# A change to a kernel

A Trainium2 kernel in Tile. Each change is traced through the code before it is run; then its result is given, and at the end why.

## The inputs

From the reference program:

~~~python
D_MODEL = 1024
BATCH = 1
SEQ = 1024
DEPTH = 2
GRID_W = 64
CTX_LEN = 256
MIX_W = D_MODEL
GROUP_W = MIX_W // 4
D_FF = 4 * D_MODEL
N_ADA = 6
EPS = 1e-6
GN_EPS = 64e-5
CHUNK = 64
S5_P = 16
S5_G = GROUP_W // S5_P
S5_N = 64
RW_HEAD = 64
RW_HEADS = GROUP_W // RW_HEAD
RW_W_RANK = 32
RW_A_RANK = 32
RW_G_RANK = 64
RW_COLS = 3 * GROUP_W + RW_W_RANK + RW_A_RANK + RW_G_RANK
RW_SPLITS = (GROUP_W, 2 * GROUP_W, 3 * GROUP_W, 3 * GROUP_W + RW_W_RANK, 3 * GROUP_W + RW_W_RANK + RW_A_RANK)
RET_HEADS = 4
RET_DK = GROUP_W // RET_HEADS
RET_DV = GROUP_W // RET_HEADS
ROPE_BASE = 10000.0
GLA_HEADS = 4
GLA_DK = 32
GLA_DV = GROUP_W // GLA_HEADS
GLA_QK = GLA_HEADS * GLA_DK
GLA_RANK = 16
GLA_TAU = 16.0
GLA_COLS = 2 * GLA_QK + 2 * GROUP_W + GLA_RANK
GLA_SPLITS = (GLA_QK, 2 * GLA_QK, 2 * GLA_QK + GROUP_W, 2 * GLA_QK + 2 * GROUP_W)
IN_TOTAL = GROUP_W + RW_COLS + 4 * GROUP_W + GLA_COLS
kernel_name = 'hybrid_s5_rwkv7_retnet_gla_dit'
~~~

The reference program's inputs, by name, type and shape:

~~~text
x: float32 [1, 1024, 1024]
c: float32 [1, 1024]
ctx: float32 [1, 256, 1024]
c_ctx: float32 [1024]
ada_w: float32 [2, 1024, 6144]
ada_b: float32 [2, 6144]
norm1_g: float32 [2, 1024]
norm2_g: float32 [2, 1024]
w_in: float32 [2, 1024, 2960]
w_out: float32 [2, 1024, 1024]
s5_lam_re: float32 [2, 2, 16, 64]
s5_lam_im: float32 [2, 2, 16, 64]
s5_log_dt: float32 [2, 2, 16]
s5_b_re: float32 [2, 2, 16, 64, 16]
s5_b_im: float32 [2, 2, 16, 64, 16]
s5_c_re: float32 [2, 2, 16, 16, 64]
s5_c_im: float32 [2, 2, 16, 16, 64]
s5_d: float32 [2, 256]
s5_glu_w: float32 [2, 256, 256]
s5_glu_b: float32 [2, 256]
rw_mu: float32 [2, 896]
rw_w0: float32 [2, 2, 256]
rw_w_up: float32 [2, 2, 32, 256]
rw_a0: float32 [2, 2, 256]
rw_a_up: float32 [2, 2, 32, 256]
rw_g_up: float32 [2, 64, 256]
rw_k_k: float32 [2, 256]
rw_k_a: float32 [2, 256]
rw_r_k: float32 [2, 4, 64]
rw_ln_g: float32 [2, 256]
rw_ln_b: float32 [2, 256]
ret_decay_logit: float32 [2, 2, 4]
ret_ln_g: float32 [2, 256]
gla_a_up: float32 [2, 2, 16, 128]
gla_a_b: float32 [2, 2, 128]
gla_ln_g: float32 [2, 256]
mlp_w1: float32 [2, 1024, 4096]
mlp_w2: float32 [2, 4096, 1024]
final_g: float32 [1024]
~~~

## The kernel

This version passes the check below. Parts that the changes do not touch are left out, as marked.

~~~python
import math
from contextlib import ExitStack
import numpy as np
import concourse.bass as bass
from concourse import mybir
F32 = mybir.dt.float32
F32R = mybir.dt.float32r
I32 = mybir.dt.int32
AF = mybir.ActivationFunctionType
OP = mybir.AluOpType
AX = mybir.AxisListType
PS = bass.MemoryType.PSUM
# ... lines 13 to 15 left out
T = SEQ + CTX
# ... lines 17 to 19 left out
NCH = T // 128
C0 = math.exp(-0.5)
def _consts():
# ... lines 23 to 33 left out
    c["bo2"] = h2
# ... lines 35 to 45 left out
    c["rwb"] = np.concatenate([be, bo], 1)
    c["rwm"] = np.concatenate([inc * be, strict * be, strict * bo, inc * bo,
# ... lines 48 to 50 left out
    c["rst64"] = r
# ... lines 52 to 55 left out
    c["yi0"] = y.reshape(128, 256)
# ... lines 57 to 82 left out
_CO = {}
_o = 0
for _n in _CN:
    _CO[_n] = (_o, _C[_n].shape[1])
# ... lines 87 to 140 left out
class K:
    def __init__(self, ctx, tc, I):
        self.ctx, self.tc, self.nc, self.I = ctx, tc, tc.nc, I
        self.n = 0
        self.pe = Pe(self.nc.tensor)
    def pool(self, name, bufs=1, space=None):
        kw = dict(space=space) if space is not None else {}
        return self.ctx.enter_context(self.tc.tile_pool(name=name, bufs=bufs, **kw))
    def setup(self):
# ... lines 150 to 152 left out
        self.consts(self.const, ("ident", "bones", "ones", "sgn"))
# ... lines 154 to 157 left out
    def consts(self, pool, names):
        for n in names:
            o, w = _CO[n]
            x = pool.tile([128, w], F32, name=f"c_{n}")
            self.nc.sync.dma_start(x, self.I["consts"][:, o:o + w])
            self.c[n] = x
# ... lines 164 to 166 left out
    def rsqrt(self, y, x, t, eps, scale=1.0, eng=None):
        nc = self.nc
        v = eng or nc.vector
# ... lines 170 to 178 left out
def rw_mix(k, j, z, zm, mu, omu, lat_only=False):
# ... lines 180 to 184 left out
    def parts(lo, hi):
        p = lo
        while p < hi:
# ... lines 188 to 216 left out
def rw_store(k, st, sm, omu, zrw, j, zt):
# ... lines 218 to 230 left out
        yield
        for c0, c1 in ((0, 512), (512, 1024), (1024, 1280)):
            ps = k.ps()
            k.pe.matmul(ps[:, :c1 - c0], k.c["bones"], sq[:, c0:c1], start=True, stop=True)
            x = st.tile([128, 512], F32, name="kkx", bufs=1)
            t = st.tile([128, 512], F32, name="kkt", bufs=1)
            x, t, y = x[:, :c1 - c0], t[:, :c1 - c0], sq[:, c0:c1]
            V.tensor_scalar(x, ps[:, :c1 - c0], 1e-12, None, op0=OP.add)
            A.activation(t, x, AF.Ln)
            A.activation(y, t, AF.Exp, scale=-0.5)
            V.tensor_tensor(t, y, y, op=OP.mult)
            V.tensor_tensor(t, t, x, op=OP.mult)
            V.tensor_scalar(t, t, -0.5, 1.5, op0=OP.mult, op1=OP.add)
            V.tensor_tensor(y, y, t, op=OP.mult)
            G.tensor_tensor(kk[:, c0:c1], kk[:, c0:c1], y, op=OP.mult)
        S.dma_start(zrw[:, 2 + ti], kk)
    elif j < 6:
        S.dma_start(zrw[:, 9 + ti], zm)
        d4, s4 = (z.rearrange("p (n c t) -> p n c t", c=2, t=64) for z in (zrw[:, ti], zm))
        S.dma_start(d4[:, :, 0], s4[:, :, 1])
        S.dma_start(d4[:, :, 1], s4[:, :, 0])
        vr = st.tile([128, T], F32, name="kk", bufs=1)
        c3 = lambda z: z.rearrange("p (n t) -> p n t", t=64)
        G.tensor_copy(c3(vr), c3(zm)[:, :, ::-1])
        S.dma_start(zrw[:, 11 + ti], vr)
    else:
        A.activation(zm[0:32], zm[0:32], AF.Tanh)
        A.activation(zm[64:128], zm[64:128], AF.Tanh, scale=0.5)
# ... lines 259 to 265 stand in the diff
        self.w = work
        self.need_ctx = need_ctx
        self.out = out
    def setup(self):
        k, nc, w = self.k, self.k.nc, self.w
        k.consts(w, ("rwm", "rwb", "rst64", "bo2", "yi0"))
        sm = self.sm
        t = lambda n, s, **kw: w.tile(s, F32, name=f"rw_{n}", **kw)
        self.w0h = t("w0h", [128, 4])
        nc.vector.tensor_scalar(self.w0h, sm["w0"], 0.5, None, op0=OP.mult)
        self.a0h = t("a0h", [128, 4])
        nc.vector.tensor_scalar(self.a0h, sm["a0"], 0.5, None, op0=OP.mult)
        self.kah = t("kah", [128, 2])
        nc.vector.tensor_scalar(self.kah, sm["ka"], 0.5, None, op0=OP.mult)
        self.RH = {}
        for d in range(2):
            for e in range(2):
                x = t(f"RH{d}{e}", [128, 4, 64])
                self.RH[d, e] = x
                nc.gpsimd.memset(x, 0.0)
# ... lines 286 to 292 stand in the diff
                nc.gpsimd.memset(x, 0.0)
                l.append(x)
        self.dY = k.dram.tile([NCH, 128, 256], F32, name="rw_dY", bufs=1)
        self.seen = set()
        self.nu = 0
    def unit1(self, p, d, pr):
        k, nc, w = self.k, self.k.nc, self.w
        V, A, G, PE = nc.vector, nc.scalar, nc.gpsimd, k.pe
        t = lambda n, s, bufs=2: w.tile(s, F32, name=f"rw_{n}", bufs=bufs)
# ... lines 302 to 308 stand in the diff
            nc.sync.dma_start(zin[:, 2:9], self.zrw[:, 2:9, tok])
            nc.sync.dma_start(zin[:, 0:2], self.zrw[:, 11:13, tok])
        vs, kk, r, kf, lo = zin[:, 0:2], zin[:, 2:4], zin[:, 4:6], zin[:, 6:8], zin[:, 8]
        def rev(ap):
            return ap[..., ::-1] if d else ap
        def v4(ap):
            return ap.rearrange("p a (c t) -> p a c t", c=2)
        pw, pa = k.ps(), k.ps()
        for ti in range(2):
            cs = slice(d * 256 + ti * 128, d * 256 + ti * 128 + 128)
            PE.matmul(pw[:, ti * 128:ti * 128 + 128], self.wup[0:32, cs], lo[0:32], start=True, stop=True)
            PE.matmul(pa[:, ti * 128:ti * 128 + 128], self.wup[32:64, cs], lo[32:64], start=True, stop=True)
# ... lines 321 to 327 stand in the diff
        ta = t("ta", [128, 2, 128])
        for ti in range(2):
            c = d * 2 + ti
            A.activation(rev(l1[:, ti]), pw[:, ti * 128:ti * 128 + 128], AF.Tanh, bias=self.w0h[:, c:c + 1], scale=0.5)
            A.activation(rev(ta[:, ti]), pa[:, ti * 128:ti * 128 + 128], AF.Tanh, bias=self.a0h[:, c:c + 1], scale=0.5)
        V.tensor_scalar(l1, l1, 1.0, None, op0=OP.add)
        cs = t("cs", [128, 2, 128])
        f = lambda x: x.rearrange("p a t -> p (a t)")
        V.tensor_tensor_scan(f(cs), k.c["rst64"], f(l1), 0.0, op0=OP.mult, op1=OP.add)
        V.tensor_tensor(l1, cs, l1, op=OP.subtract)
        kap = -0.5 * C0
        ec = t("ec", [128, 2, 128])
        A.activation(ec, cs, AF.Exp, scale=kap)
        A.activation(l1, l1, AF.Exp, scale=kap)
        A.activation(cs, cs, AF.Exp, scale=-kap)
        kt, kkt = rev(kf), rev(kk)
        ar = t("ar", [128, 2, 4, 64])
        V.tensor_tensor(ar[:, :, 1:3, :], v4(kkt), v4(l1), op=OP.mult)
        if d == 0:
            V.tensor_tensor(ar[:, :, 0::3, :], v4(r), v4(ec), op=OP.mult)
        else:
            V.tensor_tensor(ar[:, :, 3::-3, :], v4(r), v4(ec[..., ::-1]), op=OP.mult)
        bk = t("bk", [128, 2, 4, 64])
        V.scalar_tensor_tensor(l1, ta, 1.0, kkt, op0=OP.add, op1=OP.mult)
        for ti in range(2):
            V.tensor_scalar(ta[:, ti], ta[:, ti], -1.0, self.kah[:, ti:ti + 1], op0=OP.add, op1=OP.mult)
        V.scalar_tensor_tensor(ta, ta, 1.0, kt, op0=OP.add, op1=OP.mult)
        V.tensor_tensor(bk[:, :, 0::3, :], v4(l1), v4(cs), op=OP.mult)
        V.tensor_tensor(bk[:, :, 1:3, :], v4(ta), v4(cs), op=OP.mult)
        ec = v4(ec)
# ... lines 358 to 364 stand in the diff
                G.tensor_copy(u["dc"][o, hp::2], ec[s, :, c, 63])
                A.copy(u["rr"][o, hp::2], ar[s, :, x, :])
        yield
# ... lines 368 to 378 stand in the diff
        for e in range(2):
            for ti in range(2):
                for hp in range(2):
                    s = slice(hp * 64, hp * 64 + 64)
                    PE.matmul(pss[hp][:, (e * 2 + ti) * 128:(e * 2 + ti) * 128 + 128],
                              bk[s, ti, 2 * e:2 * e + 2, :], ar[s, ti, 2 * e:2 * e + 2, :], start=True, stop=True)
        for hp in range(2):
            for e, (T_, lo_) in enumerate(((TE, 64), (TO, 0))):
                m = k.c["rwm"][:, (2 * d + e) * 128:(2 * d + e) * 128 + 128]
                V.tensor_tensor(T_[:, hp::2, lo_:lo_ + 128],
                                pss[hp][:, e * 256:e * 256 + 256].rearrange("p (a x) -> p a x", a=2),
                                bc(m[:, None, :], [128, 2, 128]), op=OP.mult)
        for e in range(2):
            for ti in range(2):
                PE.transpose(ph[:, e * 256 + ti * 128:e * 256 + ti * 128 + 128], hat[:, ti, e], k.ident)
        A.activation(TE[:, :, 0:64], ph[:, 0:256].rearrange("p (h x) -> p h x", h=4), AF.Copy,
                     scale=k.c["rwb"][:, 0:1])
        A.activation(TO[:, :, 128:192], ph[:, 256:512].rearrange("p (h x) -> p h x", h=4), AF.Copy,
                     scale=k.c["rwb"][:, 1:2])
        yield
        pak, pak2 = k.ps(), k.ps()
        for h in range(4):
            PE.matmul(pak[0:64, h * 64:h * 64 + 64], TE[64:128, h, 128:192], VT[64:128, h], start=True, stop=True)
            PE.matmul(pak2[64:128, h * 64:h * 64 + 64], TO[0:64, h, 0:64], VT[0:64, h], start=True, stop=True)
        V.tensor_copy(R[0:64, :, 0, :], pak[0:64, 0:256].rearrange("p (h x) -> p h x", h=4))
        A.copy(R[64:128, :, 0, :], pak2[64:128, 0:256].rearrange("p (h x) -> p h x", h=4))
        pr["us"].append(u)
        yield
    def inv(self, pr):
        k, nc, w = self.k, self.k.nc, self.w
        S = k.dram.tile([8, 4, 32, 32], F32, name="rw_S", bufs=2)
        for b in range(4):
            T_, lo = (pr["TE"], 128) if b < 2 else (pr["TO"], 0)
            c = lo + 32 * (b % 2)
            nc.sync.dma_start(S[:, b].rearrange("x s t -> s x t"),
                              T_[32 * b:32 * b + 32].rearrange("p n h c -> p (n h) c")[:, :, c:c + 32])
        B = w.tile([128, 32, 32], F32, name="rw_B", bufs=1)
        src = S.rearrange("x b s t -> (x b) (s t)")
        nc.sync.dma_start(B.rearrange("p s t -> p (s t)"), src[None].to_broadcast([4, 32, 1024]))
        Yv = w.tile([128, 8, 32], F32, name="rw_Yv", bufs=1)
        tmp = w.tile([128, 256], F32, name="rw_tmp", bufs=1)
        eng = nc.gpsimd
        eng.tensor_copy(Yv.rearrange("p i t -> p (i t)"), k.c["yi0"])
        for s in range(31):
            n, m = 31 - s, s // 4 + 1
            o = tmp[:, 0:m * n].rearrange("p (i t) -> p i t", i=m)
            eng.tensor_tensor(o, bc(Yv[:, 0:m, s:s + 1], [128, m, n]), bc(B[:, s:s + 1, s + 1:32], [128, m, n]), op=OP.mult)
            eng.tensor_tensor(Yv[:, 0:m, s + 1:32], Yv[:, 0:m, s + 1:32], o, op=OP.add)
# ... lines 427 to 433 stand in the diff
            u["DT"] = DT[:, 4 * u["d"]:4 * u["d"] + 4]
    def unit2(self, u, act):
        k, nc, w = self.k, self.k.nc, self.w
        V, A, G, PE = nc.vector, nc.scalar, nc.gpsimd, k.pe
        t = lambda n, s, bufs=2: w.tile(s, F32, name=f"rw_{n}", bufs=bufs)
        TE, TO, R, DT, VT, rr_, dc = (u[x] for x in ("TE", "TO", "R", "DT", "VT", "rr", "dc"))
        AO, EL = self.AO[u["n"] % 2], self.EL[u["n"] % 2]
        A.copy(EL[64:128, 0, :, 0:64], VT[64:128])
        A.copy(EL[0:64, 1, :, 64:128], VT[0:64])
        A.copy(AO[0:32, :, 32:64], TE[0:32, :, 160:192])
        A.copy(AO[64:96, :, 96:128], TO[64:96, :, 32:64])
        Rf = R.rearrange("p h a x -> p h (a x)")
        p1 = k.ps()
        for h in range(4):
            PE.matmul(p1[:, h * 128:h * 128 + 128], DT[:, h], Rf[:, h], start=True, stop=True)
        z1 = t("z1", [128, 4, 128], 1)
        A.copy(z1, p1.rearrange("p (h x) -> p h x", h=4))
        yield
        p2 = k.ps()
        for h in range(4):
            PE.matmul(p2[:, h * 128:h * 128 + 128], AO[:, h], z1[:, h], start=True, stop=True)
        V.tensor_tensor(Rf, Rf, p2.rearrange("p (h x) -> p h x", h=4), op=OP.add)
        yield
        p3 = k.ps()
        for h in range(4):
            PE.matmul(p3[:, h * 128:h * 128 + 128], DT[:, h], Rf[:, h], start=True, stop=True)
        p34 = p3.rearrange("p (h a x) -> p h a x", h=4, a=2)
        A.copy(EL[0:64, 0].rearrange("p h (a x) -> p h a x", a=2), p34[0:64])
        V.tensor_copy(EL[64:128, 1].rearrange("p h (a x) -> p h a x", a=2)[:, :, ::-1, :], p34[64:128])
        yield
        pe, po = k.ps(), k.ps()
        ES = t("ES", [128, 2, 4, 128], 2)
        for h in range(4):
            PE.matmul(pe[:, h * 128:h * 128 + 128], EL[:, 0, h], TE[:, h, 0:128], start=True, stop=True)
        for h in range(4):
            PE.matmul(po[:, h * 128:h * 128 + 128], EL[:, 1, h], TO[:, h, 64:192], start=True, stop=True)
        pe4 = pe.rearrange("p (h x) -> p h x", h=4)
        po4 = po.rearrange("p (h x) -> p h x", h=4)
        for e, p4, s, c in ((0, pe4, slice(64, 128), 64), (1, po4, slice(0, 64), 0)):
            cd, cr = slice(64 - c, 128 - c), slice(c, c + 64)
            for h in range(4):
                V.scalar_tensor_tensor(ES[s, e, h, cd], k.ident[s, c:c + 64], dc[s, h:h + 1], p4[s, h, cd], op0=OP.mult, op1=OP.add)
            V.tensor_tensor(ES[s, e, :, cr], p4[s, :, cr], rr_[s], op=OP.add)
        A.copy(ES[0:64, 0], pe4[0:64])
        A.copy(ES[64:128, 1], po4[64:128])
        u["ES"] = ES
        yield
# ... lines 481 to 491 left out
                PE.matmul(py[:, h * 64:h * 64 + 64], ES[:, e, h], RHi[:, h], start=True, stop=True)
            y3 = py[:, 0:256].rearrange("p (h v) -> p h v", h=4)
            st = slice(0, 64) if e == 0 else slice(64, 128)
            ys = slice(64, 128) if e == 0 else slice(0, 64)
            yt = slice(0, 64) if e == d else slice(64, 128)
            V.tensor_copy(RHn[st], y3[st])
            if need:
                A.copy(Y[yt], py[ys, 0:256])
            yield
        if need:
            if p in self.seen:
                act.append([self.finish(p, Y), 0])
            else:
                nc.sync.dma_start(self.dY[p], Y)
                self.seen.add(p)
    def finish(self, p, Y):
        k, nc, w = self.k, self.k.nc, self.w
        V, A, G, PE = nc.vector, nc.scalar, nc.gpsimd, k.pe
        t = lambda n, s, bufs=1: w.tile(s, F32, name=f"rw_{n}", bufs=bufs)
        fin = t("fin", [128, 7, 128])
        nc.sync.dma_start(fin, self.zrw[:, 4:11, p * 128:p * 128 + 128])
        Y2 = t("Y2", [128, 256], 2)
        nc.sync.dma_start(Y2, self.dY[p])
        r, kf, lo, v = fin[:, 0:2], fin[:, 2:4], fin[:, 4], fin[:, 5:7]
        for ti in range(2):
            V.scalar_tensor_tensor(r[:, ti], r[:, ti], self.sm["rk"][:, ti:ti + 1], kf[:, ti], op0=OP.mult, op1=OP.mult)
        V.tensor_tensor(Y, Y, Y2, op=OP.add)
        y = Y.rearrange("p (h v) -> p h v", h=4)
        m = t("gm", [128, 4])
        V.tensor_reduce(m, y, axis=AX.X, op=OP.add)
        V.tensor_scalar(m, m, 1.0 / 64, None, op0=OP.mult)
        V.tensor_tensor(y, y, bc(m[:, :, None], [128, 4, 64]), op=OP.subtract)
        q = t("gq", [128, 4, 64])
        A.activation(q, y, AF.Square)
        s, rs, tt = t("gs", [128, 4]), t("grs", [128, 4]), t("gtt", [128, 4])
        V.tensor_reduce(s, q, axis=AX.X, op=OP.add)
        V.tensor_scalar(s, s, 1.0 / 64, 64e-5, op0=OP.mult, op1=OP.add)
        rsqrt_small(k, rs, s, tt)
        V.tensor_tensor(y, y, bc(rs[:, :, None], [128, 4, 64]), op=OP.mult)
        G.tensor_tensor(y, y, self.lng.rearrange("p (h v) -> p h v", h=4), op=OP.mult)
        G.tensor_tensor(y, y, self.lnb.rearrange("p (h v) -> p h v", h=4), op=OP.add)
        yield 1
        pb, pg = k.ps(), k.ps()
        for ti in range(2):
            PE.transpose(pb[:, ti * 128:ti * 128 + 128], v[:, ti], k.ident)
        for ti in range(2):
            PE.matmul(pb[:, 256 + 2 * ti:258 + 2 * ti], r[:, ti], k.c["bo2"], start=True, stop=True)
        PE.matmul(pg[:, 0:256], lo[64:128], self.wup[64:128, 0:256], start=True, stop=True)
        db = t("gdb", [128, 4])
        V.tensor_copy(db, pb[:, 256:260])
        V.tensor_tensor(q, pb[:, 0:256].rearrange("p (h v) -> p h v", h=4), bc(db[:, :, None], [128, 4, 64]), op=OP.mult)
        V.tensor_tensor(y, y, q, op=OP.add)
        V.tensor_tensor(q, y, pg[:, 0:256].rearrange("p (h v) -> p h v", h=4), op=OP.mult)
        yield 2
        po = k.ps()
        for ti in range(2):
            PE.transpose(po[:, ti * 128:ti * 128 + 128], q[:, 2 * ti:2 * ti + 2, :].rearrange("p h v -> p (h v)"), k.ident)
# ... lines 549 to 562 stand in the diff
            r += 1
            for a in list(act):
                if a[1] > 0:
                    a[1] -= 1
                    continue
                try:
                    a[1] = next(a[0]) or 0
                except StopIteration:
                    act.remove(a)
                yield
            for pr in pairs:
                if len(pr["us"]) == 2 and "DT" not in pr["us"][0]:
                    pr["us"].sort(key=lambda u: u["d"])
                    self.inv(pr)
def rr(gens, width=9):
    gens = [[g, 0] for g in gens]
    act = []
    while gens or act:
        while gens and len(act) < width:
            act.append(gens.pop(0))
        for a in list(act):
            if a[1] > 0:
                a[1] -= 1
                continue
            try:
                a[1] = next(a[0]) or 0
            except StopIteration:
                act.remove(a)
            else:
                yield
def rsqrt_small(k, y, x, t, eng=None):
    v = eng or k.nc.vector
    v.tensor_single_scalar(t.bitcast(I32), x.bitcast(I32), 1, op=OP.arith_shift_right)
    v.tensor_scalar(y.bitcast(I32), t.bitcast(I32), -1.0, 1597463007.0, op0=OP.mult, op1=OP.add)
    v.tensor_scalar(x, x, -0.5, None, op0=OP.mult)
    for _ in range(3):
        v.tensor_tensor(t, y, y, op=OP.mult)
        v.tensor_tensor(t, t, x, op=OP.mult)
        v.scalar_tensor_tensor(y, t, 1.5, y, op0=OP.add, op1=OP.mult)
def head_norm_gate(k, w, pre, py, g, lngh, out, p):
    nc = k.nc
# ... lines 604 to 616 stand in the diff
    V.tensor_tensor(q, y3, bc(rs[:, :, None], [128, 4, 64]), op=OP.mult)
    V.tensor_tensor(q, q, th.rearrange("p (h v) -> p h v", h=4), op=OP.mult)
    yield 3
    po = k.ps()
    for ti in range(2):
        PE.transpose(po[:, ti * 128:ti * 128 + 128], q[:, 2 * ti:2 * ti + 2, :].rearrange("p h v -> p (h v)"), k.ident)
    out(p, po)
    yield
BORD = [1, 0] + list(range(NCH - 1, 1, -1))
class Gla:
    def __init__(self, k, q, kf, alo, vg, aup, gab, lngh, work, need_ctx, out):
        self.k, self.q, self.kf, self.alo, self.vg = k, q, kf, alo, vg
        self.aup, self.gab, self.lngh = aup, gab, lngh
        self.w, self.need_ctx, self.out = work, need_ctx, out
    def t(self, n, s, bufs=1):
        return self.w.tile(s, F32, name=f"gl_{n}", bufs=bufs)
    def load(self, name, src, bufs=2):
        x = self.t(name, [src.shape[0], src.shape[1]], bufs)
        self.k.nc.sync.dma_start(x, src)
        return x
    def update(self, d, n, p, kh, v):
        k, nc, t = self.k, self.k.nc, self.t
        pk = k.ps()
        k.pe.transpose(pk[:, 0:128], kh, k.ident)
        kt = t("kt", [128, 128], 2)
        nc.scalar.copy(kt, pk[:, 0:128])
        yield
        pu = k.ps()
        for h in range(4):
            k.pe.matmul(pu[32 * h:32 * h + 32, 0:64], kt[:, 32 * h:32 * h + 32], v[:, 64 * h:64 * h + 64], start=True, stop=True)
        x = t(f"sc{d}", [128, 64], NCH if d else 3)
        if n == 0:
            nc.vector.tensor_copy(x, pu[:, 0:64])
        else:
            nc.vector.scalar_tensor_tensor(x, self.sn[d][n - 1], self.dec[:, d, p:p + 1], pu[:, 0:64], op0=OP.mult, op1=OP.add)
        self.sn[d].append(x)
    def expand(self, d, sc):
        x = self.t(f"sx{d}", [128, 4, 64], 1)
        self.k.nc.vector.tensor_tensor(x, bc(sc[:, None, :], [128, 4, 64]), bc(self.k.c["bo4"][:, :, None], [128, 4, 64]),
                                       op=OP.mult)
        return x.rearrange("p h v -> p (h v)")
    def chunk(self, p):
        k, nc, t = self.k, self.k.nc, self.t
        V, A, G, PE = nc.vector, nc.scalar, nc.gpsimd, k.pe
        si = 1.0 / 16
        tk = slice(p * 128, p * 128 + 128)
        need = p >= 2 or self.need_ctx
        kf = self.load("kf", self.kf[:, tk], 3)
        v = self.load("v", self.vg[tk, 0:256], 3)
        bf, P, I = self.bf[:, tk], self.pb[:, p, 0:128], self.pb[:, p, 1:129]
        kh = t("kh", [128, 128], 2)
        G.tensor_tensor(kh, bc(bf[:, 127:128], [128, 128]), bf, op=OP.subtract)
        A.activation(kh, kh, AF.Exp, scale=si)
# ... lines 670 to 676 stand in the diff
                sh = [128, 64 // h, h]
                ab, ai = bc(b_[:, :, 0, h - 1:h], sh), bc(i_[:, :, 0, h - 1:h], sh)
                EK, EQ = v4(L[:, 0, lv]), v4(L[:, 1, lv])
                if h > 1:
                    G.tensor_tensor(EK[:, :, 0], ab, b_[:, :, 0], op=OP.subtract)
                    G.tensor_tensor(EK[:, :, 1], p_[:, :, 1], ai, op=OP.subtract)
                G.tensor_tensor(EQ[:, :, 0], ai, p_[:, :, 0], op=OP.subtract)
                G.tensor_tensor(EQ[:, :, 1], b_[:, :, 1], ab, op=OP.subtract)
            A.activation(L[:, 0, 0:6], L[:, 0, 0:6], AF.Exp, scale=si)
            A.activation(L[:, 1, 0:7], L[:, 1, 0:7], AF.Exp, scale=si)
            V.tensor_tensor(L[:, 0, 0:6], L[:, 0, 0:6], bc(kf[:, None, :], [128, 6, 128]), op=OP.mult)
            V.tensor_tensor(L[:, 1, 0:7], L[:, 1, 0:7], bc(q[:, None, :], [128, 7, 128]), op=OP.mult)
            A.copy(L[:, 1, 7], q)
            qf, qb = t("qf", [128, 128], 2), t("qb", [128, 128], 2)
            A.activation(qf, bf, AF.Exp, scale=si)
            G.tensor_tensor(qf, qf, q, op=OP.mult)
            G.tensor_tensor(qb, bc(I[:, 127:128], [128, 128]), P, op=OP.subtract)
            A.activation(qb, qb, AF.Exp, scale=si)
            G.tensor_tensor(qb, qb, q, op=OP.mult)
        yield
        if p < NCH - 1:
            yield from self.update(0, p, p, kh, v)
        if not need:
            return
        yield
        ps4 = []
        BM = t("BM", [128, 4, 6, 32], 1)
        AT = t("AT", [128, 4, 128], 2)
        for h in range(4):
            hs = slice(32 * h, 32 * h + 32)
            ps = k.ps()
            for lv, c in ((0, 1), (1, 0)):
                for a in range(2):
                    b = a ^ c
                    PE.matmul(ps[64 * a:64 * a + 64, 64 * b:64 * b + 64], L[hs, 0, lv, 64 * a:64 * a + 64],
                              L[hs, 1, lv, 64 * b:64 * b + 64], start=True, stop=True)
            for lv in range(2, 6):
                for j in range(4):
                    js = slice(32 * j, 32 * j + 32)
                    c = 128 + (lv - 2) * 32
                    PE.matmul(ps[32 * j:32 * j + 32, c:c + 32], L[hs, 0, lv, js], L[hs, 1, lv, js], start=True, stop=True)
            for j in range(4):
                js = slice(32 * j, 32 * j + 32)
                PE.matmul(ps[32 * j:32 * j + 32, 256:320].rearrange("p (l t) -> p l t", l=2), kf[hs, js],
                          L[hs, 1, 6:8, js], start=True, stop=True)
            A.copy(AT[:, h], ps[:, 0:128])
            V.tensor_tensor(BM[:, h], ps[:, 128:320].rearrange("p (l t) -> p l t", l=6),
                            k.c["glm"].rearrange("p (l t) -> p l t", l=6), op=OP.mult)
            if h % 2:
                yield
        AD = t("AD", [128, 4, 32], 2)
        V.tensor_reduce(AD, BM.rearrange("p h l t -> p h t l"), axis=AX.X, op=OP.add)
        for j in range(4):
            js = slice(32 * j, 32 * j + 32)
            G.tensor_copy(AT[js, :, js], AD[js])
        n = BORD.index(p)
        xs = [(qf, self.expand(0, self.sn[0][p - 1]))] if p else []
        xs += [(qb, self.expand(1, self.sn[1][n - 1]))] if n else []
        yield
        py = k.ps()
        for j, (a, x) in enumerate(xs):
            PE.matmul(py[:, 0:256], a, x, start=j == 0, stop=False, skip_group_check=True)
        for h in range(4):
            PE.matmul(py[:, 64 * h:64 * h + 64], AT[:, h], v[:, 64 * h:64 * h + 64],
                      start=not xs and h == 0, stop=h == 3, skip_group_check=True)
        yield from head_norm_gate(k, self.w, "gl", py, g, self.lngh, self.out, p)
    def back(self, n):
        k, nc, t = self.k, self.k.nc, self.t
        p = BORD[n]
        tk = slice(p * 128, p * 128 + 128)
        kf = self.load("kf", self.kf[:, tk], 3)
        v = self.load("v", self.vg[tk, 0:256], 3)
        kh = t("kh", [128, 128], 2)
        nc.scalar.activation(kh, self.pb[:, p, 0:128], AF.Exp, scale=1.0 / 16)
        nc.gpsimd.tensor_tensor(kh, kh, kf, op=OP.mult)
        yield
        yield from self.update(1, n, p, kh, v)
        yield
    def run(self):
        k, nc, t = self.k, self.k.nc, self.t
        V, A, G, PE = nc.vector, nc.scalar, nc.gpsimd, k.pe
        k.consts(self.w, ("glm", "rst128", "bo4"))
        self.bf, self.pb = t("bf", [128, T]), t("pb", [128, NCH, 129])
# ... lines 760 to 766 stand in the diff
                ps = k.ps()
                PE.matmul(ps[:, :n], self.aup[:, d * 128:d * 128 + 128], alo, start=True, stop=True)
                e, l = x[:, 512 * d:512 * d + n], x[:, 1536:1536 + n]
                A.activation(e, ps[:, :n], AF.Abs, bias=self.gab[:, d:d + 1])
                A.activation(e, e, AF.Exp, scale=-1.0)
                A.activation(e, e, AF.Ln, bias=1.0)
                V.tensor_scalar(l, ps[:, :n], self.gab[:, d:d + 1], 0.0, op0=OP.add, op1=OP.min)
                V.tensor_tensor(l, l, e, op=OP.subtract)
                for p in range(c0 // 128, c1 // 128):
                    o = self.bf[:, p * 128:p * 128 + 128] if d == 0 else self.pb[:, p, 1:129]
                    V.tensor_tensor_scan(o, k.c["rst128"], l[:, p * 128 - c0:p * 128 - c0 + 128], 0.0,
                                         op0=OP.mult, op1=OP.add)
                yield
        self.dec = t("dec", [128, 2, NCH])
        A.activation(self.dec[:, 0], self.bf.rearrange("p (n t) -> p n t", t=128)[:, :, 127], AF.Exp, scale=1.0 / 16)
        A.activation(self.dec[:, 1], self.pb[:, :, 128], AF.Exp, scale=1.0 / 16)
        self.sn = [[], []]
        yield
        yield from rr([self.back(n) for n in range(NCH - 1)], 2)
        yield from rr([self.chunk(p) for p in range(NCH)], 2)
def ret_decays(k, w, dl, work):
    V = k.nc.vector
    n = dl.shape[-1]
    t = lambda m: work.tile([128, n], F32, name=f"rd_{m}")
    ax, e, u, u2, s = t("ax"), t("e"), t("u"), t("u2"), t("s")
    V.tensor_scalar(ax, dl, -1.0, None, op0=OP.mult)
    V.tensor_tensor(ax, ax, dl, op=OP.min)
    exp_acc(k, work, e, ax, "rd")
# ... lines 795 to 836 left out
class Ret:
# ... lines 838 to 840 left out
    def t(self, n, s, bufs=1):
        return self.w.tile(s, F32, name=f"rt_{n}", bufs=bufs)
    def load(self, name, p, c0, c1, bufs=2):
        x = self.t(name, [128, c1 - c0], bufs)
        self.k.nc.sync.dma_start(x, self.z[p * 128:p * 128 + 128, c0:c1])
        return x
# ... lines 847 to 865 left out
    def back(self, n):
        p = BORD[n]
        kk, v = self.load("kb", p, 256, 512), self.load("v", p, 512, 768, 3)
# ... lines 869 to 871 left out
    def chunk(self, p):
# ... lines 873 to 875 left out
        kk, v = self.load("kb", p, 256, 512), self.load("v", p, 512, 768, 3)
        if need:
            q, g = self.load("q", p, 0, 256), self.load("g", p, 768, 1024)
        if p < NCH - 1:
# ... lines 880 to 903 left out
        py = k.ps()
# ... lines 905 to 917 left out
    def run(self):
        k, nc, t, w = self.k, self.k.nc, self.t, self.w
        V, A, G, PE = nc.vector, nc.scalar, nc.gpsimd, k.pe
        k.consts(w, ("rtf", "rtb", "rmf", "rmb", "rtok"))
# ... lines 922 to 939 left out
        k.consts(w, ("rtq",))
# ... lines 941 to 947 left out
        self.sb = [[t(f"S{d}{n}", [128, 2, 128]) for n in range(NCH if d else 3)] for d in range(2)]
# ... lines 949 to 951 left out
        yield from rr([self.back(n) for n in range(NCH - 1)], 2)
        yield from rr([self.chunk(p) for p in range(NCH)], 2)
class S5:
# ... lines 955 to 965 left out
    def params(self):
# ... lines 967 to 982 left out
        s1, sh, th = t("s1"), t("sh"), t("th")
        A.activation(s1, y, AF.Sin)
        A.activation(sh, y, AF.Sin, scale=0.5)
        A.activation(th, x, AF.Tanh, scale=0.5)
# ... lines 987 to 993 left out
        V.scalar_tensor_tensor(re, e1, 1.0, th, op0=OP.add, op1=OP.mult)
# ... lines 995 to 1053 left out
        for d0 in range(0, 32, 4):
# ... lines 1055 to 1080 left out
            gq = (d0 % 16) // 4
            if gq == 0:
                pl = k.ps()
            for j in range(4):
                dg = d0 + j
                PE.matmul(pl[32 * j:32 * j + 32, gq * 128:gq * 128 + 128], bb[:, dg:dg + 2, :].rearrange("p g q -> p (g q)"),
                          (CA[:, j, 0:8] if d == 0 else CA[:, j, 1:9]).rearrange("p a q -> p (a q)"), start=True, stop=True)
            if gq == 3:
# ... lines 1089 to 1100 left out
    def table(self, d, g0):
# ... lines 1102 to 1113 left out
        while a < 160:
# ... lines 1115 to 1244 left out
class Net:
    def __init__(self, k, I, out):
        self.k, self.I, self.out = k, I, out
# ... lines 1248 to 1272 left out
    def cond(self):
# ... lines 1274 to 1276 left out
        nc.sync.dma_start(cc, self.I["cond"])
# ... lines 1278 to 1281 left out
    def ada(self, i, q, pool, bufs=2):
# ... lines 1283 to 1285 left out
        for kt in range(8):
            for j in range(4):
                if j % 2 == 0:
# ... lines 1289 to 1291 left out
                    nc.sync.dma_start(w, self.I["ada_w"][i, kt * 128:kt * 128 + 128, c:c + 1024])
# ... lines 1293 to 1361 left out
    def layer(self, i):
        k, nc, I = self.k, self.k.nc, self.I
        last = i == DEPTH - 1
        sm, mod = self.sm[i], self.mod[i]
        tag = f"L{i}"
# ... lines 1367 to 1371 left out
        if i == 0:
            self.xd = [I["xT"][:, c0:c1].rearrange("(k p) t -> p k t", p=128) for c0, c1 in BLK]
# ... lines 1374 to 1384 left out
        run(rr(ng))
# ... lines 1386 to 1389 left out
        z = self.z = {n: k.dram.tile(s, F32, name=f"z_{n}{i}") for n, s in
                      (("rw", [128, RW_ROWS, T]), ("u", [128, 16, 160]), ("gq", [128, T]), ("gk", [128, T]), ("ga", [16, T]),
# ... lines 1392 to 1397 left out
        rw = Rwkv(k, z["rw"], sm, self.load(w, "rw_up", I["rwup"][i]), self.brow(w, "rw_lng", I["rw_ln_g"][i]),
                  self.brow(w, "rw_lnb", I["rw_ln_b"][i]), w, not last, self.mixout(w, "rw", 2))
# ... lines 1400 to 1421 left out
        g2 = self.modg(sm["n2"], mod[:, 32:40])
        norms = {}
        self.wout(i, mix, ob[:1])
        h = mix
        for b in ob:
            n = BLK[b][1] - BLK[b][0]
            norms[b] = self.norm(self.x[b], n, g2, mod[:, 24:32], 1 if b == 0 else 0, h[b][0], h[b][1], npool)
        self.wout(i, mix, ob[1:], norms[ob[0]])
        for b in ob[1:]:
            run(norms[b])
        npool.release()
        hid = self.pool(tag + "hid", "left")
        gens = [(self.mlp(i, h, hid, ob), 815)]
        if not last:
            gens.append((chain([self.ada(i + 1, q, hid, 2) for q in range(3)]), 20))
        merge(k, gens)
        hid.release()
        mp.release()
        if not last:
            self.xd = []
            xs = k.dram.tile([128, 8, T], F32, name="xs")
            for b, (c0, c1) in enumerate(BLK):
                nc.sync.dma_start(xs[:, :, c0:c1], self.x[b])
                self.xd.append(xs[:, :, c0:c1])
    def load(self, pool, name, src):
        x = pool.tile(list(src.shape), F32, name=name)
        self.k.nc.sync.dma_start(x, src)
        return x
# ... lines 1450 to 1456 stand in the diff
    def s5_params(self, i, w):
        self.s5 = S5(self.k, self.sm[i], self.load(w, "s5bc", self.I["s5bc"][i]), None, w)
        yield from self.s5.params()
    def s5_all(self, i, adas):
        k = self.k
        w = self.pool(f"L{i}s5p", "right")
        gens = [(self.s5_params(i, w), 75)]
        if adas:
            gens.append((chain([self.ada(i, q, w, 4) for q in adas]), 15))
        yield from merged(k, gens)
        w.release()
        while not self.uready:
            yield 2000
        yield from self.s5_run(i)
    def s5_run(self, i):
        k, nc = self.k, self.k.nc
        s5 = self.s5
        s5.u = self.z["u"]
        w1 = self.pool(f"L{i}s5a", "right")
        yield from s5.run(w1)
        w1.release()
        w1 = self.pool(f"L{i}s5b", "right")
        gw = self.load(w1, "s5gw", self.I["s5_glu_w"][i].rearrange("(a p) c -> p a c", p=128))
        def out(j, o):
            m = w1.tile([128, 160, 8], F32, name="s5_mix", bufs=2)
            nc.scalar.activation(m, o.rearrange("p s c -> p c s"), AF.Copy, scale=0.25)
            nc.scalar.dma_start(self.z["mix"][:, j], m.rearrange("p c s -> p (c s)"))
        yield from s5.glu(w1, gw, out)
        w1.release()
    def ret_run(self, i, last):
        k, nc, I = self.k, self.k.nc, self.I
        w = self.pool(f"L{i}rt", "right")
        dl = w.tile([128, 8], F32, name="rt_dl")
        nc.sync.dma_start(dl, I["ret_dl"][i][None, :].to_broadcast([128, 8]))
        g = Ret(k, self.z["ret"], dl, self.brow(w, "rt_lng", I["ret_ln_g"][i], 0.5), w, not last,
# ... lines 1492 to 1494 left out
    def gla_run(self, i, last):
        k, nc, I, z = self.k, self.k.nc, self.I, self.z
        w = self.pool(f"L{i}gl", "right")
        yield from Gla(k, z["gq"], z["gk"], z["ga"], z["gvg"], self.load(w, "gl_aup", I["gaup"][i]), self.sm[i]["gab"],
                       self.brow(w, "gl_lng", I["gla_ln_g"][i], 0.5), w, not last, self.mixout(w, "gl", 6)).run()
# ... lines 1500 to 1517 left out
    def proj(self, i, h, wp, last):
        k, nc, I, sm, z = self.k, self.k.nc, self.I, self.sm[i], self.z
        V, A, G = nc.vector, nc.scalar, nc.gpsimd
        W = I["w_in"][i]
        st = self.pool(f"L{i}st1", "left")
        k.consts(st, ("cos", "sin"))
        allc, latc = list(range(2, NCH)) + [0, 1], list(range(2, NCH))
# ... lines 1525 to 1554 left out
        st = self.pool(f"L{i}st2", "left")
# ... lines 1556 to 1573 left out
        st = self.pool(f"L{i}st3", "left")
# ... lines 1575 to 1581 left out
        yield from self.fm(h, wt, 0, LATB if last else BORDER, gqk(z["gq"], 1.0))
# ... lines 1583 to 1586 left out
        al = st.tile([128, NCH, 16], F32, name="al")
# ... lines 1588 to 1592 left out
        for p in range(0, NCH, 4):
            n = min(4, NCH - p)
# ... lines 1595 to 1600 left out
    def wout(self, i, mix, bs, side=iter(())):
        k, nc, mod = self.k, self.k.nc, self.mod[i]
        for c in range(0, 1024, 256):
            if not bs:
                break
            wt = self.wcols(self.wpo, self.I["w_out"][i], c, 256)
# ... lines 1607 to 1619 left out
    def mlp(self, i, h, hid, ob):
        k, nc, I = self.k, self.k.nc, self.I
# ... lines 1622 to 1633 left out
        for f in range(0, DFF, 256):
            wt = self.wcols(self.wpo, I["mlp_w1"][i], f, 256)
            w2 = [self.split(self.wpo, I["mlp_w2"][i, f + j * 128:f + j * 128 + 128, :][:, None, :], 1, 1024) for j in range(2)]
# ... lines 1637 to 1654 left out
        while pend:
            second(*pend.pop(0))
    def run(self):
        k, nc, I = self.k, self.k.nc, self.I
        self.sm, self.mod = [], []
        ns = sum(c for _, c in SMALL)
        for i in range(DEPTH):
            x = k.const.tile([128, ns], F32, name=f"small{i}")
            nc.sync.dma_start(x, I["small"][i])
# ... lines 1664 to 1670 left out
        nc.sync.dma_start(fg, I["fg"])
# ... lines 1672 to 1696 left out
def merged(k, gens):
    act = [[0.0, t, g] for g, t in gens]
    while act:
# ... lines 1700 to 1711 left out
def body(ctx, tc, I, out):
    k = K(ctx, tc, I)
    k.setup()
    ctx.enter_context(tc.manual_schedule(engines={mybir.EngineType.PE}))
    Net(k, I, out).run()
def lay(inp):
# ... lines 1718 to 1720 left out
    return {
        "xT": np.ascontiguousarray(np.concatenate([np.asarray(inp["ctx"])[0], np.asarray(inp["x"])[0]], 0).T),
        "cond": np.ascontiguousarray(c.reshape(128, 16)),
        "consts": CONSTS, "small": st(lay_small), "rwup": st(lay_rwup), "s5bc": st(lay_s5),
# ... lines 1725 to 1729 left out
def kernel(**inputs):
# ... lines 1731 to 1734 left out
    arrays, I = {}, {}
    for n, a in lay(inputs).items():
        arrays[f"in_{n}_dram"] = a
        I[n] = nc.dram_tensor(f"in_{n}_dram", a.shape, F32, kind="ExternalInput").ap()
    out = nc.dram_tensor("out_0_dram", (D, SEQ), F32, kind="ExternalOutput").ap()
    with _tile.TileContext(nc, schedule_with_timeline_sim=True) as tc, ExitStack() as ctx:
        body(ctx, tc, I, out)
    r = _run(nc, [arrays], core_ids=[0])
    return np.ascontiguousarray(np.asarray(r.results[0]["out_0_dram"]).T)[None]
~~~

## The check

Each version is built for the chip and then run in the instruction-level simulator with its race detector on. The run must end, and the outputs must be finite and agree with the reference within bounds. A version can fail by a data race, a semaphore race, a deadlock, NaN or inf, wrong values, a read of memory that it has not written, or a refusal by the build. The simulator fills memory that was never written with NaN and refuses most reads of bytes that still belong to an earlier tile. Tile gives a tile its slot at its first write; tiles of one tag take their slots in the order in which the code first writes them, while other ready work may be reordered; a deadlock over slots is found when the kernel is built. The race detector takes semaphore waits and drains, with what follows from them, as order. Queue order serves between TensorE's matmuls and transposes, except in the row-tile case below; on another engine it does not order a compute instruction's write after an earlier compute instruction's read, whatever the distance. It also counts as data races, when nothing orders them, two engines on one PSUM bank and 32-partition quadrant, reads included; two matmuls from different row tiles of one tiling mode into one bank and quadrant; and two Pool instructions in which different Q7 cores both read or both write the same 16 partitions, the cores being counted from each operand's start partition. A wait on an engine's compute instruction covers its earlier compute instructions. Most reads of SBUF or PSUM bytes last written under another tensor's name are refused, padding included.

## Change 1, to the kernel above

~~~diff
--- before.py
+++ after.py
@@ -259,7 +259,7 @@
         V.tensor_scalar(zm[64:128], zm[64:128], 0.5, 0.5, op0=OP.mult, op1=OP.add)
         S.dma_start(zrw[:, 8], zm)
 class Rwkv:
-    R, OFF = 7, 4
+    R, LAT, NP = 5, 11, 3
     def __init__(self, k, zrw, sm, wup, lng, lnb, work, need_ctx, out):
         self.k, self.zrw = k, zrw
         self.sm, self.wup, self.lng, self.lnb = sm, wup, lng, lnb
@@ -286,7 +286,7 @@
                 a = 0 if e == 0 else 64
                 nc.gpsimd.tensor_copy(x[a:a + 64], bc(k.ident[a:a + 64, None, a:a + 64], [64, 4, 64]))
         self.DT, self.AO, self.EL = [], [], []
-        for l, n, name, s in ((self.DT, 2, "DT", [128, 8, 128]), (self.AO, 2, "AO", [128, 4, 128]),
+        for l, n, name, s in ((self.DT, self.NP, "DT", [128, 8, 128]), (self.AO, 2, "AO", [128, 4, 128]),
                               (self.EL, 2, "EL", [128, 2, 4, 128])):
             for j in range(n):
                 x = t(f"{name}{j}", s)
@@ -302,7 +302,7 @@
         tok = slice(p * 128, p * 128 + 128)
         u = dict(p=p, d=d, n=self.nu)
         self.nu += 1
-        zin = t("zin", [128, 9, 128], 3)
+        zin = t("zin", [128, 9, 128], 2)
         if d == 0:
             nc.sync.dma_start(zin, self.zrw[:, 0:9, tok])
         else:
@@ -321,7 +321,7 @@
         pv = k.ps()
         for ti in range(2):
             PE.transpose(pv[:, ti * 128:ti * 128 + 128], vs[:, ti], k.ident)
-        u["VT"] = VT = t("VT", [128, 4, 64], self.nb1)
+        u["VT"] = VT = t("VT", [128, 4, 64], 2 * self.NP)
         A.copy(VT, pv[:, 0:256].rearrange("p (h v) -> p h v", h=4))
         yield
         l1 = t("l1", [128, 2, 128])
@@ -358,7 +358,7 @@
         hat = t("hat", [128, 2, 2, 128], 1)
         V.tensor_tensor(hat, bk.rearrange("p a (c s) t -> p a c (s t)", c=2), bc(ec[:, :, :, 63:64], [128, 2, 2, 128]),
                         op=OP.mult)
-        u["dc"], u["rr"] = t("dc", [128, 4], self.nb1), t("rr", [128, 4, 64], self.nb1)
+        u["dc"], u["rr"] = t("dc", [128, 4], 2 * self.NP), t("rr", [128, 4, 64], 2 * self.NP)
         for hp in range(2):
             s = slice(hp * 64, hp * 64 + 64)
             for o, c, x in ((slice(64, 128), 0, 0), (slice(0, 64), 1, 3)):
@@ -368,11 +368,11 @@
         ph, pv = k.ps(), k.ps()
         for ti in range(2):
             PE.transpose(pv[:, ti * 128:ti * 128 + 128], ar[:, ti, 1:3, :].rearrange("p c t -> p (c t)"), k.ident)
-        u["R"] = R = t("R", [128, 4, 2, 64], self.nb1)
+        u["R"] = R = t("R", [128, 4, 2, 64], 2 * self.NP)
         A.copy(R[:, :, 1, :], pv[:, 0:256].rearrange("p (h x) -> p h x", h=4))
         for n in ("TE", "TO"):
             if n not in pr:
-                pr[n] = t(n, [128, 2, 4, 192], self.nb1 // 2)
+                pr[n] = t(n, [128, 2, 4, 192], self.NP)
             u[n] = pr[n][:, d]
         TE, TO = u["TE"], u["TO"]
         pss = [k.ps(), k.ps()]
@@ -427,7 +427,7 @@
         S2 = k.dram.tile([8, 4, 8, 4, 32], F32, name="rw_S2", bufs=2)
         for j in range(4):
             nc.sync.dma_start(S2[:, :, :, j].rearrange("x b i t -> (x b) i t"), Yv[32 * j:32 * j + 32])
-        DT = self.DT[pr["n"] % 2]
+        DT = self.DT[pr["n"] % self.NP]
         for b in range(4):
             nc.sync.dma_start(DT[32 * b:32 * b + 32, :, 32 * b:32 * b + 32], S2[:, b].rearrange("x i j t -> (i j) x t"))
         for u in pr["us"]:
@@ -549,14 +549,14 @@
         self.out(p, po)
         yield
     def run(self):
-        R, OFF = self.R, self.OFF
-        self.nb1 = 4
+        R, LAT = self.R, self.LAT
         order = [(p, (1 - p) if p < 2 else (11 - p)) for p in range(NCH)]
         pairs, act, r = [], [], 0
-        while act or r < R * (NCH + 1):
+        while act or r <= R * (NCH - 1) + LAT:
+            b, q = divmod(r - LAT, R)
+            if q == 0 and 0 <= b < NCH:
+                act += [[self.unit2(u, act), 0] for u in pairs[b]["us"]]
             b, q = divmod(r, R)
-            if q == OFF and 0 < b <= NCH:
-                act += [[self.unit2(u, act), 0] for u in pairs[b - 1]["us"]]
             if q == 0 and b < NCH:
                 pairs.append(dict(n=b, us=[]))
                 act += [[self.unit1(order[b][d], d, pairs[b]), 0] for d in range(2)]
@@ -604,13 +604,13 @@
     V, A, G, PE = nc.vector, nc.scalar, nc.gpsimd, k.pe
     t = lambda n, s, bufs=2: w.tile(s, F32, name=f"{pre}_{n}", bufs=bufs)
     y3 = py[:, 0:256].rearrange("p (h v) -> p h v", h=4)
-    q = t("nq", [128, 4, 64])
+    q = t("nq", [128, 4, 64], 1)
     A.activation(q, y3, AF.Square)
     s, rs, tt = t("ns", [128, 4]), t("nrs", [128, 4]), t("ntt", [128, 4])
     V.tensor_reduce(s, q, axis=AX.X, op=OP.add)
     V.tensor_scalar(s, s, 1.0 / 64, 1e-6, op0=OP.mult, op1=OP.add)
     rsqrt_small(k, rs, s, tt)
-    th = t("nth", [128, 256])
+    th = t("nth", [128, 256], 1)
     A.activation(th, g, AF.Tanh, scale=0.5)
     V.scalar_tensor_tensor(th, th, 1.0, g, op0=OP.add, op1=OP.mult)
     G.tensor_tensor(th, th, lngh, op=OP.mult)
@@ -670,7 +670,7 @@
         G.tensor_tensor(kh, kh, kf, op=OP.mult)
         if need:
             q, g = self.load("q", self.q[:, tk]), self.load("g", self.vg[tk, 256:512])
-            L = t("L", [128, 2, 8, 128], 2)
+            L = t("L", [128, 2, 8, 128], 1)
             for lv, h in enumerate((64, 32, 16, 8, 4, 2, 1)):
                 v4 = lambda x: x.rearrange("p (n a t) -> p n a t", a=2, t=h)
                 b_, i_, p_ = v4(bf), v4(I), v4(P)
@@ -760,7 +760,7 @@
         V.memset(self.pb[:, :, 0], 0.0)
         for c0, c1 in ((0, 256), (256, 768), (768, 1280)):
             n = c1 - c0
-            x = t("L", [128, 2, 8, 128], 2).rearrange("p a b t -> p (a b t)")
+            x = t("L", [128, 2, 8, 128], 1).rearrange("p a b t -> p (a b t)")
             alo = x[0:16, 1024:1024 + n]
             nc.sync.dma_start(alo, self.alo[:, c0:c1])
             for d in range(2):
@@ -1450,7 +1450,7 @@
     def mixout(self, pool, name, kt):
         nc = self.k.nc
         def f(p, po):
-            o = pool.tile([128, 256], F32, name=f"{name}_mix", bufs=2)
+            o = pool.tile([128, 256], F32, name=f"{name}_mix", bufs=1 if name == "gl" else 2)
             nc.scalar.copy(o, po[:, 0:256])
             nc.scalar.dma_start(self.z["mix"][:, kt:kt + 2, p * 128:p * 128 + 128], o.rearrange("p (a t) -> p a t", a=2))
         return f
~~~

### Trace

1. Hunks in order.
- `R, LAT, NP = 5, 11, 3` replaces `R, OFF`: the round schedule of Rwkv.
- DT: `self.NP` persistent tiles of [128,8,128] instead of 2.
- `zin`: 3 slots become 2.
- `VT`, `dc`, `rr`, `R`: `2 * self.NP` = 6 slots instead of 4.
- `TE`, `TO`: 3 slots instead of 2.
- `inv`: DT index `% self.NP`.
- `Rwkv.run`: unit2 of pair b starts in round 5b+11, unit1 of pair b in round 5b.
- `head_norm_gate`: `nq` and `nth` go from 2 slots to 1, for prefixes rt and gl.
- `L` in `Gla.chunk` and in `Gla.run`: 2 slots become 1.
- `mixout`: `gl_mix` goes to 1 slot.

2. Round arithmetic. unit1 has four yields, so pair b runs its steps in rounds 5b to 5b+3, and `inv` follows at the end of round 5b+3. unit2 begins in 5b+11, so `u["DT"]` exists by then. First: b=0 starts at r=11. Middle: b=4 starts at 31. Last: b=9 starts at 56. The loop condition is `r <= 5*9+11 = 56`, so round 56 is entered and the last pair starts. For r<11, divmod gives negative b, excluded by `0 <= b`. `self.nb1` is removed, and every printed use of it is replaced. No missing trip.

3. Does a slot in Rwkv get reused too early or wait on later code? VT of pair b+3 is first written in round 5b+15, and unit2(b) reads VT in 5b+11. dc and rr: new write 5b+16, last printed read in unit2 step 4, 5b+14. R: write 5b+17, read 5b+13. TE and TO: write 5b+17, read 5b+14. DT: `inv` of b+3 at the end of 5b+18, reads in 5b+11 and 5b+13. Every reader precedes the reuse in code order. AO and EL stay at two, indexed by `u["n"] % 2`: the next pair writes in 5b+16, after the EL read in 5b+14. These close. `zin` with 2 slots: each unit reads its tile only in its steps 1 and 2 (`kt, kkt, r` included), rounds 5b and 5b+1, and the next pair needs slots at 5b+5.

4. `z1` keeps one slot, and unit1 work now lies between its two users. Round 5b+11 writes p1 for d=0 and d=1. In round 5b+12 unit1(b+2) step 3 takes four PSUM tiles per unit, ahead of `p2` of d=0. The `z1` copy of d=1 waits for `p2` of d=0, so its p1 holds one PSUM slot meanwhile. The eight other tiles are emptied by copies that do not need `z1`. If slots come from a free pool, one held slot does not stop them. The number of slots in `k.ps` is left out, so this remains a doubt, not a finding.

5. `L` in `Gla.run`. Three trips, (0,256), (256,768), (768,1280), each create `x` and finish all reads before the next trip's first write, the `alo` load. One slot serves in code order. The last is released before the chunks begin.

6. `L` in `Gla.chunk`. How many are live at once? The driver is `rr([self.chunk(p) for p in range(NCH)], 2)`: chunks 0 and 1 enter `act` together and advance alternately, one step each. In layer 0 `need_ctx` is `not last`, hence true, so both take the `if need:` branch and both create an `L`.
- Step 1: L written (`EK`, `EQ`, exps, multiplies), first `yield`.
- Step 2: `update` up to its yield, after the `kt` copy.
- Step 3: the rest of `update`, then `yield`.
- Step 4: h=0 and h=1, whose matmuls read `L[hs, 0, lv, ...]` and `L[hs, 1, ...]`, then `if h % 2: yield`.
- Step 5: h=2 and h=3, also reading L, then `yield`.

Code order on TensorE is therefore: chunk 0 h=0,1; chunk 1 h=0,1; chunk 0 h=2,3; chunk 1 h=2,3. Neither chunk has a delayed yield before this: all yields up to step 6 are bare, so `a[1]` is 0 and the lockstep holds.

7. Slots for these. Chunk 0's L takes the single slot. Chunk 1's L gets it at its first write, `G.tensor_tensor(EK[:, :, 0], ...)`, which must await release of chunk 0's L. That release needs all readers of chunk 0's L, including the h=2 and h=3 matmuls in step 5. Chunk 1's h=0 matmuls read chunk 1's L, so they wait for that Pool write.

Can TensorE issue chunk 0's h=2 first? `ctx.enter_context(tc.manual_schedule(engines={mybir.EngineType.PE}))` puts PE under manual schedule, in the order the code gives. Chunk 1's h=0 stands before chunk 0's h=2. The circle is closed: chunk 1 h=0 matmul, on chunk 1's L, on release of chunk 0's L, on chunk 0's h=2 matmul, on chunk 1's h=0 matmul by PE order. With 2 slots chunk 1 had its own L, and no such edge existed. The body of the `Pe` wrapper is left out; nothing printed shows it reordering across generator steps.

8. Does another generator's interleaving break the lockstep? `merged` only chooses when `Gla.run` advances; inside it, `rr` still alternates chunk 0 and chunk 1. No interleaving moves chunk 0's step 5 ahead of chunk 1's step 4.

9. `nq`, `nth` and `gl_mix` with one slot: chunk 1's `q` waits for chunk 0's transposes into `po`, and chunk 1's own transposes come after them in code order. No PE instruction that needs the second `q` precedes the first's reader. `nth` is read only by elementwise work before `yield 3`. `gl_mix` is released by its store. BM already has one slot in the version before the change, which passes. These close.

10. Space: Rwkv grows (TE and TO by 6 KiB each, R and DT by 4 KiB each, VT and rr by 2 KiB each) against savings of 4.5 KiB in `zin`, 8 KiB in L and some small tiles. The total cannot be formed from the printed lines.

11. Weighing. The circle over `gl_L` arises in layer 0, with chunks 0 and 1, on every schedule that keeps PE order, and the slot wait is found when the kernel is built. The PSUM doubt in step 4 would give the same kind of failure. No race or wrong value is seen, as Tile orders the remaining accesses. The forecast is a deadlock over the single slot of L.

Verdict before the run: it deadlocks (chance of passing: 4 in 100).

### Result

The version deadlocked.

~~~text
DeadlockException: Deadlock detected!
Tile rw_fin_10935 (needed by I-10936, InstDMACopy from kernel.py::512) is waiting for a slot of tag 'rw_fin' (without tag= or offset=, a tile's tag is its name) of pool 'L0rw' (bufs=1); all of that tag's slots are held by rw_fin_10902.
Tile gl_nth_9492 (needed by I-9493, InstActivation from kernel.py::614) is waiting for a slot of tag 'gl_nth' (without tag= or offset=, a tile's tag is its name) of pool 'L0gl' (bufs=1); all of that tag's slots are held by gl_nth_9350.
Tile gl_g_9623 (needed by I-9624, InstDMACopy from kernel.py::635) is waiting for a slot of tag 'gl_g' (without tag= or offset=, a tile's tag is its name) of pool 'L0gl' (bufs=2); all of that tag's slots are held by gl_g_8792, gl_g_9572.
Tile gl_qf_9657 (needed by I-9659, InstActivation from kernel.py::691) is waiting for a slot of tag 'gl_qf' (without tag= or offset=, a tile's tag is its name) of pool 'L0gl' (bufs=2); all of that tag's slots are held by gl_qf_8826, gl_qf_9606.
Tile gl_qb_9658 (needed by I-9661, InstTensorTensor from kernel.py::693) is waiting for a slot of tag 'gl_qb' (without tag= or offset=, a tile's tag is its name) of pool 'L0gl' (bufs=2); all of that tag's slots are held by gl_qb_8776, gl_qb_9607.
Tile gl_L_8794 (needed by I-8825, InstTensorCopy from kernel.py::689) is waiting for a slot of tag 'gl_L' (without tag= or offset=, a tile's tag is its name) of pool 'L0gl' (bufs=1); all of that tag's slots are held by gl_L_8743.
Tile gl_sx1_10142 (needed by I-10143, InstTensorTensor from kernel.py::655) is waiting for a slot of tag 'gl_sx1' (without tag= or offset=, a tile's tag is its name) of pool 'L0gl' (bufs=1); all of that tag's slots are held by gl_sx1_9315.
Tile gl_kf_9613 (needed by I-9614, InstDMACopy from kernel.py::635) is waiting for a slot of tag 'gl_kf' (without tag= or offset=, a tile's tag is its name) of pool 'L0gl' (bufs=3); all of that tag's slots are held by gl_kf_8731, gl_kf_8782, gl_kf_9562.
[cut]
~~~

## Trying a fix

Steps 6 and 7 found this fault: gl_L_8794, chunk 1's tile, waits with bufs=1 for gl_L_8743, chunk 0's, because width 2 interleaves their matmuls in PE order. Advancing Gla's chunks one at a time removes that interleaving and keeps the single L slot.

~~~diff
--- before.py
+++ after.py
@@ -784,5 +784,5 @@
         yield
         yield from rr([self.back(n) for n in range(NCH - 1)], 2)
-        yield from rr([self.chunk(p) for p in range(NCH)], 2)
+        yield from rr([self.chunk(p) for p in range(NCH)], 1)
 def ret_decays(k, w, dl, work):
     V = k.nc.vector
~~~

With width 1 every matmul that reads one chunk's L precedes the next chunk's L write and matmuls, so the circle cannot form. No tile grows, and the number of yields seen by `merged` is unchanged. What remains is the PSUM doubt of step 4 and the bufs of Y in left-out lines; the first deadlock may hide either of these. A pass is somewhat more likely than not. Chance of passing: 72 in 100.

The patched version passed the check.

The run confirms that the deadlock was the last obstacle to this check; the patched version was not run on a chip. The patch cures the fault with more order than needed: it gives up the interleaving of whole Gla chunks on TensorE. Dropping `if h % 2: yield` from `Gla.chunk` would not be enough: chunk 9 skips `update`, so its matmuls on L would still stand before chunk 8's. All hunks of the change stay, though none was proven alone, and the doubts about PSUM, Y and space did not materialise.

## Why change 1 failed

The deciding rule comes from the code and the check: a slot is taken at a tile's first write and freed after its last access, read or write, and an engine under `manual_schedule` keeps program order. In that engine's order no reader of one tile may then stand behind a reader of the next tile in the same slot. Before the change, two slots let both chunks in flight hold an L, so width 2 was safe.

On a chip. The build stops while the instructions are being ordered, so no program exists and nothing reaches a chip.

The trace in hindsight. Steps 6 and 7 decided it, and the cause was the real one.

Step 7 is false where it says "at its first write, `G.tensor_tensor(EK[:, :, 0], ...)`". The message names I-8825, an InstTensorCopy, as the instruction that needs the second L: by its place two lines before the `qf` activation, `A.copy(L[:, 1, 7], q)`. The circle does not depend on which write came first.

The patched version leaves `z1`, the round schedule and every tile size as they were. Its pass settles step 4's doubt about PSUM and step 10's about space for this kernel. It agrees with step 9 for Ret, whose chunks still run two at a time with one `nq` and one `nth`. For Gla it does not test step 9, since its chunks now run one at a time.

Step 7 rested on the `Pe` wrapper, which is left out, and on reading `manual_schedule` as program order, which no printed line states. The deadlock and the pass of the patched version agree with both.

To carry over. When a tag loses slots, count the generators in flight that hold a tile of it across a `yield`. If they outnumber the slots, and an engine under manual schedule must issue a read of the tile that waits for a slot before the last read of every tile that holds one of that tag's slots, the build deadlocks.
